# Moving the last output tile's scaled copy from VectorE to ScalarE, and reordering the waits ahead of the norm statistics on TensorE

A Trainium2 kernel in raw Bass, reviewed for correctness before it was run.

## The reference

~~~python
import jax, jax.numpy as jnp
from jax import lax
import numpy as np
import math
D_MODEL = 1024
BATCH = 1
SEQ = 512
DEPTH = 1
CTX_LEN = 256
GRID_W = 64
RET_W = D_MODEL // 2
RET_HEADS = 4
RET_HEAD_DIM = RET_W // RET_HEADS
FOURIER_W = D_MODEL - RET_W
FOURIER_GROUPS = 4
FOURIER_GROUP_DIM = FOURIER_W // FOURIER_GROUPS
MIX_W = RET_W + FOURIER_W
IN_W = 4 * RET_W + FOURIER_W
D_FF = ((8 * D_MODEL // 3 + 127) // 128) * 128
CONV_WIDTH = 3
CHUNK = 128
ROPE_BASE = 10000.0
NORM_EPS = 1e-6
N_MOD = 6
def rms_norm(x, g):
    xf = x.astype(jnp.float32)
    xf = xf * lax.rsqrt(jnp.mean(xf * xf, axis=-1, keepdims=True) + NORM_EPS)
    return xf.astype(x.dtype) * g
def modulate(h, shift, scale):
    return h * (1 + scale) + shift
def adaln(cond, w, b):
    return jnp.split(jax.nn.silu(cond) @ w + b, N_MOD, axis=-1)
def split_heads(t):
    bsz, length, _ = t.shape
    return t.reshape(bsz, length, RET_HEADS, RET_HEAD_DIM).transpose(0, 2, 1, 3).astype(jnp.float32)
def axial_rope(length):
    t = jnp.arange(length)
    row = (t // GRID_W).astype(jnp.float32)
    col = (t % GRID_W).astype(jnp.float32)
    n_freq = RET_HEAD_DIM // 4
    freqs = ROPE_BASE ** (-jnp.arange(n_freq, dtype=jnp.float32) / n_freq)
    ang = jnp.concatenate([row[:, None] * freqs, col[:, None] * freqs], axis=-1)
    return jnp.cos(ang), jnp.sin(ang)
def apply_rope(t, cos, sin):
    half = RET_HEAD_DIM // 2
    t1, t2 = t[..., :half], t[..., half:]
    return jnp.concatenate([t1 * cos - t2 * sin, t1 * sin + t2 * cos], axis=-1)
def retention_scan(q, k, v, log_gamma, init_state, strict):
    bsz, heads, length, dk = q.shape
    dv = v.shape[-1]
    n_chunks = length // CHUNK
    pos = jnp.arange(CHUNK, dtype=jnp.float32)
    diff = pos[:, None] - pos[None, :]
    mask = diff > 0 if strict else diff >= 0
    dmask = jnp.where(mask[None], jnp.exp(jnp.where(mask, diff, 0.0)[None] * log_gamma[:, None, None]), 0.0)
    qc = q.reshape(bsz, heads, n_chunks, CHUNK, dk)
    kc = k.reshape(bsz, heads, n_chunks, CHUNK, dk)
    vc = v.reshape(bsz, heads, n_chunks, CHUNK, dv)
    scores = jnp.einsum('bhncd,bhnmd->bhncm', qc, kc) * dmask[:, None]
    intra = jnp.einsum('bhncm,bhnme->bhnce', scores, vc)
    zeta = jnp.exp((CHUNK - 1 - pos)[None, :] * log_gamma[:, None])
    xi = jnp.exp((pos + 1)[None, :] * log_gamma[:, None])
    kv = jnp.einsum('bhnmd,bhnme->nbhde', kc * zeta[None, :, None, :, None], vc)
    chunk_decay = jnp.exp(CHUNK * log_gamma)[None, :, None, None]
    def step(state, kv_i):
        return state * chunk_decay + kv_i, state
    _, prev = lax.scan(step, init_state, kv)
    cross = jnp.einsum('bhncd,nbhde->bhnce', qc * xi[None, :, None, :, None], prev)
    return (intra + cross).reshape(bsz, heads, length, dv)
def context_states(h_ctx, w_in, lg_f, lg_b):
    kv = h_ctx @ w_in[:, RET_W:3 * RET_W]
    k, v = jnp.split(kv, 2, axis=-1)
    k = split_heads(k) * RET_HEAD_DIM ** -0.5
    v = split_heads(v)
    length = k.shape[2]
    m = jnp.arange(length, dtype=jnp.float32)
    w_f = jnp.exp((length - 1 - m)[None, :] * lg_f[:, None])
    w_b = jnp.exp(m[None, :] * lg_b[:, None])
    s_f = jnp.einsum('bhld,hl,bhle->bhde', k, w_f, v)
    s_b = jnp.einsum('bhld,hl,bhle->bhde', k, w_b, v)
    return s_f, s_b
def fourier_mix(f):
    bsz, length, _ = f.shape
    fg = f.reshape(bsz, length, FOURIER_GROUPS, FOURIER_GROUP_DIM).astype(jnp.float32)
    out = jnp.fft.fft2(fg, axes=(1, 3), norm="ortho").real
    return out.reshape(bsz, length, FOURIER_W).astype(f.dtype)
def token_mixer(h, w_in, w_out, lg_f, lg_b, init_f, init_b, rope):
    proj = h @ w_in
    q, k, v, g, f = jnp.split(proj, [RET_W, 2 * RET_W, 3 * RET_W, 4 * RET_W], axis=-1)
    q = split_heads(q)
    k = split_heads(k) * RET_HEAD_DIM ** -0.5
    v = split_heads(v)
    if rope is not None:
        q = apply_rope(q, *rope)
        k = apply_rope(k, *rope)
    o_f = retention_scan(q, k, v, lg_f, init_f, strict=False)
    flip = lambda t: jnp.flip(t, axis=2)
    o_b = flip(retention_scan(flip(q), flip(k), flip(v), lg_b, init_b, strict=True))
    o = o_f + o_b
    o = o * lax.rsqrt(jnp.mean(o * o, axis=-1, keepdims=True) + NORM_EPS)
    bsz, length = h.shape[0], h.shape[1]
    o = o.transpose(0, 2, 1, 3).reshape(bsz, length, RET_W).astype(h.dtype)
    ret = o * jax.nn.silu(g)
    return jnp.concatenate([ret, fourier_mix(f)], axis=-1) @ w_out
def conv_ffn(h, w_up, conv_w, conv_b, w_down, rows):
    bsz, length, _ = h.shape
    u = (h @ w_up).reshape(bsz, rows, length // rows, 2 * D_FF)
    up = jnp.pad(u, ((0, 0), (0, 0), (1, 1), (0, 0)))
    u = up[:, :, :-2] * conv_w[0] + up[:, :, 1:-1] * conv_w[1] + up[:, :, 2:] * conv_w[2] + conv_b
    a, b = jnp.split(u.reshape(bsz, length, 2 * D_FF), 2, axis=-1)
    return (jax.nn.silu(a) * b) @ w_down
def first_inputs(seed: int = 0) -> dict:
    key = jax.random.key(seed)
    ks = jax.random.split(key, 20)
    nrm = lambda k, shape, s: jax.random.normal(k, shape, jnp.float32) * s
    base = 1.0 - 2.0 ** (-5.0 - jnp.arange(RET_HEADS, dtype=jnp.float32))
    logit = jnp.log(base / (1.0 - base))
    return {
        "x": nrm(ks[0], (BATCH, SEQ, D_MODEL), 1.0),
        "c": nrm(ks[1], (BATCH, D_MODEL), 1.0),
        "ctx": nrm(ks[2], (BATCH, CTX_LEN, D_MODEL), 1.0),
        "c_ctx": nrm(ks[3], (D_MODEL,), 1.0),
        "w_ada": nrm(ks[4], (DEPTH, D_MODEL, N_MOD * D_MODEL), D_MODEL ** -0.5),
        "b_ada": nrm(ks[5], (DEPTH, N_MOD * D_MODEL), 0.02),
        "g_mix_pre": 1.0 + nrm(ks[6], (DEPTH, D_MODEL), 0.05),
        "g_mix_post": 1.0 + nrm(ks[7], (DEPTH, D_MODEL), 0.05),
        "g_ffn_pre": 1.0 + nrm(ks[8], (DEPTH, D_MODEL), 0.05),
        "g_ffn_post": 1.0 + nrm(ks[9], (DEPTH, D_MODEL), 0.05),
        "w_in": nrm(ks[10], (DEPTH, D_MODEL, IN_W), D_MODEL ** -0.5),
        "ret_decay_fwd": logit[None] + nrm(ks[11], (DEPTH, RET_HEADS), 0.1),
        "ret_decay_bwd": logit[None] + nrm(ks[12], (DEPTH, RET_HEADS), 0.1),
        "w_out": nrm(ks[13], (DEPTH, MIX_W, D_MODEL), MIX_W ** -0.5),
        "w_up": nrm(ks[14], (DEPTH, D_MODEL, 2 * D_FF), D_MODEL ** -0.5),
        "conv_w": nrm(ks[15], (DEPTH, CONV_WIDTH, 2 * D_FF), CONV_WIDTH ** -0.5),
        "conv_b": nrm(ks[16], (DEPTH, 2 * D_FF), 0.02),
        "w_down": nrm(ks[17], (DEPTH, D_FF, D_MODEL), D_FF ** -0.5),
    }
def first_block(x, c, ctx, c_ctx, w_ada, b_ada, g_mix_pre, g_mix_post, g_ffn_pre, g_ffn_post,
              w_in, ret_decay_fwd, ret_decay_bwd, w_out, w_up, conv_w, conv_b, w_down):
    seq_len = x.shape[1]
    rows = seq_len // GRID_W
    rope = axial_rope(seq_len)
    ctx_s = ctx
    for layer in range(DEPTH):
        lg_f = jax.nn.log_sigmoid(ret_decay_fwd[layer].astype(jnp.float32))
        lg_b = jax.nn.log_sigmoid(ret_decay_bwd[layer].astype(jnp.float32))
        sh_a, sc_a, gt_a, sh_f, sc_f, gt_f = [m[:, None, :] for m in adaln(c, w_ada[layer], b_ada[layer])]
        csh_a, csc_a, cgt_a, csh_f, csc_f, cgt_f = adaln(c_ctx, w_ada[layer], b_ada[layer])
        h_ctx = modulate(rms_norm(ctx_s, g_mix_pre[layer]), csh_a, csc_a)
        s_f, s_b = context_states(h_ctx, w_in[layer], lg_f, lg_b)
        h_lat = modulate(rms_norm(x, g_mix_pre[layer]), sh_a, sc_a)
        mix = token_mixer(h_lat, w_in[layer], w_out[layer], lg_f, lg_b, s_f, s_b, rope)
        x = x + gt_a * rms_norm(mix, g_mix_post[layer])
        h_ffn = modulate(rms_norm(x, g_ffn_pre[layer]), sh_f, sc_f)
        ffn = conv_ffn(h_ffn, w_up[layer], conv_w[layer], conv_b[layer], w_down[layer], rows)
        x = x + gt_f * rms_norm(ffn, g_ffn_post[layer])
        if layer + 1 < DEPTH:
            zero = jnp.zeros_like(s_f)
            mix_c = token_mixer(h_ctx, w_in[layer], w_out[layer], lg_f, lg_b, zero, zero, None)
            ctx_s = ctx_s + cgt_a * rms_norm(mix_c, g_mix_post[layer])
            h_cffn = modulate(rms_norm(ctx_s, g_ffn_pre[layer]), csh_f, csc_f)
            ffn_c = conv_ffn(h_cffn, w_up[layer], conv_w[layer], conv_b[layer], w_down[layer], 1)
            ctx_s = ctx_s + cgt_f * rms_norm(ffn_c, g_ffn_post[layer])
    return x
CONV_WIDTH_2 = D_MODEL // 2
CONV_KERNEL = 31
N_HEADS = 8
HEAD_DIM = 64
ATT_WIDTH = N_HEADS * HEAD_DIM
N_BRANCH = 2
D_FF_2 = -(-8 * D_MODEL // (3 * 256)) * 256
IN_COLS = 2 * CONV_WIDTH_2 + 3 * ATT_WIDTH + N_BRANCH * D_MODEL
Q_BLOCK = 128
EPS = 1e-6
def rmsnorm(x, g):
    xf = x.astype(jnp.float32)
    y = xf * lax.rsqrt(jnp.mean(xf * xf, axis=-1, keepdims=True) + EPS)
    return (y * g.astype(jnp.float32)).astype(x.dtype)
def layernorm(x, g, b):
    xf = x.astype(jnp.float32)
    mu = jnp.mean(xf, axis=-1, keepdims=True)
    xc = xf - mu
    y = xc * lax.rsqrt(jnp.mean(xc * xc, axis=-1, keepdims=True) + EPS)
    return (y * g.astype(jnp.float32) + b.astype(jnp.float32)).astype(x.dtype)
def causal_depthwise_conv(u, w, b):
    ch = u.shape[-1]
    y = lax.conv_general_dilated(
        u, w[:, None, :].astype(u.dtype), window_strides=(1,), padding=[(CONV_KERNEL - 1, 0)],
        dimension_numbers=("NWC", "WIO", "NWC"), feature_group_count=ch)
    return y + b
def stick_breaking_attention(q, k, v):
    s_len = q.shape[1]
    scale = 1.0 / math.sqrt(q.shape[-1])
    qf = q.astype(jnp.float32) * scale
    kf = k.astype(jnp.float32)
    vf = v.astype(jnp.float32)
    outs = []
    for start in range(0, s_len, Q_BLOCK):
        end = start + Q_BLOCK
        z = jnp.einsum("bqhd,bkhd->bhqk", qf[:, start:end], kf[:, :end])
        t_idx = start + jnp.arange(Q_BLOCK)[:, None]
        s_idx = jnp.arange(end)[None, :]
        causal = s_idx < t_idx
        log_keep = jnp.where(causal, jax.nn.log_sigmoid(-z), 0.0)
        log_after = lax.cumsum(log_keep, axis=3, reverse=True) - log_keep
        a = jnp.where(causal, jnp.exp(jax.nn.log_sigmoid(z) + log_after), 0.0)
        outs.append(jnp.einsum("bhqk,bkhd->bqhd", a, vf[:, :end]))
    return jnp.concatenate(outs, axis=1).astype(q.dtype)
def hybrid_mixer(h, w_in, conv_w, conv_b, conv_ln_g, conv_ln_b, w_conv_out, w_att_out, w_o):
    b, s, _ = h.shape
    proj = h @ w_in
    glu_in, qkv, gates = jnp.split(proj, [2 * CONV_WIDTH_2, 2 * CONV_WIDTH_2 + 3 * ATT_WIDTH], axis=-1)
    u_val, u_gate = jnp.split(glu_in, 2, axis=-1)
    u = u_val * jax.nn.sigmoid(u_gate)
    u = causal_depthwise_conv(u, conv_w, conv_b)
    u = jax.nn.silu(layernorm(u, conv_ln_g, conv_ln_b))
    y_conv = u @ w_conv_out
    qkv = qkv.reshape(b, s, 3, N_HEADS, HEAD_DIM)
    o = stick_breaking_attention(qkv[:, :, 0], qkv[:, :, 1], qkv[:, :, 2])
    y_att = o.reshape(b, s, ATT_WIDTH) @ w_att_out
    g_conv, g_att = jnp.split(gates, 2, axis=-1)
    merged = jax.nn.sigmoid(g_conv) * y_conv + jax.nn.sigmoid(g_att) * y_att
    return merged @ w_o
def swiglu_ffn(h, w_ffn_in, w_ffn_out):
    gate, up = jnp.split(h @ w_ffn_in, 2, axis=-1)
    return (jax.nn.silu(gate) * up) @ w_ffn_out
def _normal(k, shape, scale):
    return jax.random.normal(k, shape, jnp.float32) * scale
def second_inputs(seed: int = 0) -> dict:
    key = jax.random.key(seed)
    ks = jax.random.split(key, 20)
    D = D_MODEL
    return {
        "x": _normal(ks[0], (BATCH, SEQ, D), 1.0),
        "c": _normal(ks[1], (BATCH, D), 1.0),
        "ada_w": _normal(ks[2], (DEPTH, D, 6 * D), D ** -0.5),
        "ada_b": _normal(ks[3], (DEPTH, 6 * D), 0.02),
        "pre_mix_g": 1.0 + _normal(ks[4], (DEPTH, D), 0.02),
        "post_mix_g": 1.0 + _normal(ks[5], (DEPTH, D), 0.02),
        "pre_ffn_g": 1.0 + _normal(ks[6], (DEPTH, D), 0.02),
        "post_ffn_g": 1.0 + _normal(ks[7], (DEPTH, D), 0.02),
        "w_in": _normal(ks[8], (DEPTH, D, IN_COLS), D ** -0.5),
        "conv_w": _normal(ks[9], (DEPTH, CONV_KERNEL, CONV_WIDTH_2), CONV_KERNEL ** -0.5),
        "conv_b": _normal(ks[10], (DEPTH, CONV_WIDTH_2), 0.02),
        "conv_ln_g": 1.0 + _normal(ks[11], (DEPTH, CONV_WIDTH_2), 0.02),
        "conv_ln_b": _normal(ks[12], (DEPTH, CONV_WIDTH_2), 0.02),
        "w_conv_out": _normal(ks[13], (DEPTH, CONV_WIDTH_2, D), CONV_WIDTH_2 ** -0.5),
        "w_att_out": _normal(ks[14], (DEPTH, ATT_WIDTH, D), ATT_WIDTH ** -0.5),
        "w_o": _normal(ks[15], (DEPTH, D, D), D ** -0.5),
        "w_ffn_in": _normal(ks[16], (DEPTH, D, 2 * D_FF_2), D ** -0.5),
        "w_ffn_out": _normal(ks[17], (DEPTH, D_FF_2, D), D_FF_2 ** -0.5),
    }
def second_block(x, c, ada_w, ada_b, pre_mix_g, post_mix_g, pre_ffn_g, post_ffn_g, w_in, conv_w, conv_b,
              conv_ln_g, conv_ln_b, w_conv_out, w_att_out, w_o, w_ffn_in, w_ffn_out):
    c_act = jax.nn.silu(c)
    for l in range(DEPTH):
        mod = c_act @ ada_w[l] + ada_b[l]
        sh1, sc1, ga1, sh2, sc2, ga2 = [m[:, None, :] for m in jnp.split(mod, 6, axis=-1)]
        h = rmsnorm(x, pre_mix_g[l]) * (1.0 + sc1) + sh1
        y = hybrid_mixer(h, w_in[l], conv_w[l], conv_b[l], conv_ln_g[l], conv_ln_b[l],
                         w_conv_out[l], w_att_out[l], w_o[l])
        x = x + ga1 * rmsnorm(y, post_mix_g[l])
        h = rmsnorm(x, pre_ffn_g[l]) * (1.0 + sc2) + sh2
        y = swiglu_ffn(h, w_ffn_in[l], w_ffn_out[l])
        x = x + ga2 * rmsnorm(y, post_ffn_g[l])
    return x
def setup_inputs(seed=0):
    out = dict(first_inputs(seed))
    for name, value in second_inputs(seed + 1).items():
        if name != "x":
            out[name + "_2"] = value
    return out
def reference(
    x, c, ctx, c_ctx, w_ada, b_ada, g_mix_pre, g_mix_post, g_ffn_pre, g_ffn_post, w_in,
    ret_decay_fwd, ret_decay_bwd, w_out, w_up, conv_w, conv_b, w_down, c_2, ada_w_2, ada_b_2,
    pre_mix_g_2, post_mix_g_2, pre_ffn_g_2, post_ffn_g_2, w_in_2, conv_w_2, conv_b_2,
    conv_ln_g_2, conv_ln_b_2, w_conv_out_2, w_att_out_2, w_o_2, w_ffn_in_2, w_ffn_out_2,
):
    x = first_block(
        x, c, ctx, c_ctx, w_ada, b_ada, g_mix_pre, g_mix_post, g_ffn_pre, g_ffn_post, w_in,
        ret_decay_fwd, ret_decay_bwd, w_out, w_up, conv_w, conv_b, w_down,
    )
    return second_block(
        x, c_2, ada_w_2, ada_b_2, pre_mix_g_2, post_mix_g_2, pre_ffn_g_2, post_ffn_g_2, w_in_2,
        conv_w_2, conv_b_2, conv_ln_g_2, conv_ln_b_2, w_conv_out_2, w_att_out_2, w_o_2,
        w_ffn_in_2, w_ffn_out_2,
    )
_drawn_inputs = setup_inputs
def setup_inputs(seed=0):
    import zlib
    import numpy as np
    out = dict(_drawn_inputs(seed))
    spreads = {}
    factors = {'conv_b': 5.012,
     'pre_mix_g_2': 5.974,
     'post_mix_g_2': 6.766,
     'pre_ffn_g_2': 16.84,
     'post_ffn_g_2': 29.122,
     'conv_b_2': 8.0,
     'conv_ln_g_2': 29.369,
     'conv_ln_b_2': 28.141}
    for name, (base, spread) in spreads.items():
        noise = np.random.default_rng([zlib.crc32(name.encode()), seed]).standard_normal(out[name].shape)
        drawn = base * np.exp(spread * noise) if base else spread * noise
        out[name] = __import__('jax').numpy.asarray(drawn.astype(out[name].dtype))
    for name, factor in factors.items():
        out[name] = (out[name] * factor).astype(out[name].dtype)
    return out
~~~

## The kernel before

This version passed the check below.

Parts that the change does not touch are left out, as marked.

~~~python
from contextlib import ExitStack
import numpy as np
import concourse.bass as bass
from concourse import mybir
P = 128
D, L, LC = 1024, 512, 256
KT = D // P
TT, TC = L // P, LC // P
HEADS, HD = 4, 128
RET = HEADS * HD
GROUPS = 4
FF = ((8 * D // 3 + 127) // 128) * 128
FT = FF // P
ROW = 64
NH2, HD2 = 8, 64
CW = 512
CT = CW // P
TAPS = 31
EPS = 1e-6
CH = 2048
NEG = -1e30
C_Q, C_KV, C_F, C_DFT, C_G = 0, 2, 6, 9, (8, 10)
C_OUT = 11
C_UP = 15
C_DOWN = C_UP + FT
C_U = C_DOWN + 12
C_K2, C_V2, C_Q2, C_GATES = C_U + 4, C_U + 6, C_U + 8, C_U + 10
C_MERGE = C_GATES + 8
C_O = C_MERGE + 4
C_UP2 = C_O + 4
C_DOWN2 = C_UP2 + FT
N_CHUNKS = C_DOWN2 + FT // 2
ADA_FIRST = 8
ADA_W = 1024
ADA_GROUPS = 10
STEPS_UP = 24
STEPS_DOWN = STEPS_UP + FT + 12
STEPS = KT * ADA_GROUPS
VECS = [("c", KT), ("cc", KT), ("c2", KT), ("b_ada", 48), ("b_ada2", 48), ("g0", KT), ("p0", KT), ("g1", KT),
        ("p1", KT), ("g2", KT), ("p2", KT), ("g3", KT), ("p3", KT), ("cw", 3 * 2 * FT), ("cb", 2 * FT),
        ("cw2", TAPS * CT), ("cb2", CT), ("lng", CT), ("lnb", CT), ("dec", 2 * HEADS), ("mpos", 2 * TC)]
VAT = {}
# ... lines 43 to 46 left out
NV = _at
B_OUT, B_UP = 0, KT
B_DOWN = B_UP + 2 * FT
B_U = B_DOWN + KT
B_K2, B_V2, B_Q2, B_MERGE = B_U + 8, B_U + 12, B_U + 16, B_U + 20
B_O = B_MERGE + 16
B_UP2 = B_O + KT
B_DOWN2 = B_UP2 + 2 * FT
SHIFT_AT, SCALE_AT, GATE_AT = {1: 8, 2: 32, 3: 56}, {1: 16, 2: 40, 3: 64}, {0: 0, 1: 24, 2: 48, 3: 72}
PAIRS = 2 * NH2
SP_W = 11 * P
GATE_ORDER = (*range(12), "mean", 12, 13, "var", 14, 15)
HALVES = tuple(1 if j in (-1, 5, 10, 16) else 2 for j in range(-1, PAIRS + 1))
TAPS_AT = (2, 7, 4, 10, 5, 5, 7, 8, 5, 5, 7, 6)
GATE_HI_AT, GATE_LO_AT = (-1, 1, 4, 6, 8, 10, 12, 14), (0, 2, 5, 7, 9, 11, 13, 15)
SLOTS = 3
Y_BANKS = {0: (2, 3, 0, 1), 1: (2, 3, 0, 1), 2: (0, 1, 2, 3), 3: (2, 3, 0, 1)}
U_BANKS = (0, 2, 4, 2)
BAND = L + (TT - 1) * P
HALF, FOLD = L // 2, L // 2 + 2
DFT_W = 4 * FOLD
DOWN_AT = (0, 8, 14, FT)
MIX_ORDER = (4, 0, 5, 1, 6, 7, 2, 3)
def build(nc, weights, ada, ada_later, x_t, ctx_t, vecs, rope, band, pos, csd, masks, sel, x_rows, gain_row, out):
    F, R = mybir.dt.float32, mybir.dt.float32r
    ALU, ACT = mybir.AluOpType, mybir.ActivationFunctionType
    mult, add, sub = ALU.mult, ALU.add, ALU.subtract
    stack = ExitStack()
    with stack:
        KB = 1024
# ... lines 77 to 90 left out
        ACC_AT = base[0]
# ... lines 92 to 110 left out
        W_AT = base[0]
        raw, WH = fix("raw", [P, SLOTS, CH]), fix("WH", [P, SLOTS, CH], R)
        WL = over("WL", [P, SLOTS, CH], W_AT, R)
        HALF_AT = base[0]
        ada_half = fix("ada_half", [P, 2, ADA_W])
        U = base[0]
# ... lines 117 to 152 left out
        GH, GL = over("GH", [P, FT, L], U, R), over("GL", [P, FT, L], U + 44 * KB, R)
# ... lines 154 to 179 left out
        bank = [stack.enter_context(nc.psum_tensor(f"bank{i}", [P, 512], F)) for i in range(8)]
        sems = {}
        class Sems:
            def __getattr__(self, name):
                if name not in sems:
                    sems[name] = stack.enter_context(nc.semaphore(name))
                return sems[name]
        s = Sems()
        x_in = [stack.enter_context(nc.semaphore(f"x{i}_in")) for i in range(4)]
        adaf_in = [stack.enter_context(nc.semaphore(f"adaf{i}_in")) for i in range(ADA_FIRST)]
        raw_in = [stack.enter_context(nc.semaphore(f"raw{i}_in")) for i in range(SLOTS)]
        ada_in = [stack.enter_context(nc.semaphore(f"ada_half{i}_in")) for i in range(2)]
# ... lines 192 to 297 left out
        def _(act):
            A = nc.scalar.activation
            own = Chain(act, s.act_own)
            def split_hi(c, width=CH):
                slot = c % SLOTS
                act.wait_ge(raw_in[slot], 16 * (c // SLOTS) + 16)
                A(WH[:, slot, 0:width], raw[:, slot, 0:width], ACT.Copy).then_inc(s.hi_done, 1)
            def norm_hi(m, tmp, hi, width, mul_s, done_s, shift):
                for k in range(KT):
                    act.wait_ge(mul_s, m * KT + k + 1)
                    A(hi[:, k, :], tmp[:, k % 4, 0:width], ACT.Identity, bias=shift(k)).then_inc(done_s, 1)
            def inverse_root(to, mean_of, scale, ready):
                own.link(A(to, mean_of, ACT.Ln, bias=eps[:, :], scale=scale))
                A(to, to, ACT.Exp, scale=-0.5).then_inc(ready, 1)
            def pin_ln_exp():
                act.preload_act_table_set("natural_log_exp_and_others")
# ... lines 314 to 320 left out
            for k in range(0, KT, 2):
                act.wait_ge(x_in[k // 2], 16)
                A(xsq[:, k, :], xT[:, k, :], ACT.Square).then_inc(s.sq_ready, 1)
            act.wait_ge(s.stat_done, 1)
            act.wait_ge(s.const_set, 2)
            inverse_root(xroot, bank[4][:, 0:P], 1.0 / D, s.xroot_ready)
            def half_hi(c, half):
                at = slice(CH // 2 * half, CH // 2 * half + CH // 2)
                if half == 0:
                    act.wait_ge(raw_in[c], 16)
                A(WH[:, c, at], raw[:, c, at], ACT.Copy).then_inc(s.hi_done if half else s.hi_half, 1)
            for c in range(KT):
                act.wait_ge(s.mod0_sum, c + 1)
                if c >= 2:
                    act.wait_ge(s.mod0_done, c - 1)
                A(m0row[:, c % 2, :], bank[6 + c % 2][:, 0:256], ACT.Copy).then_inc(s.mod0_row, 1)
                if c == 0:
                    half_hi(0, 0)
# ... lines 339 to 355 left out
            def rope_pair(p, bank0, dst, c, of, first):
                for n in range(2):
# ... lines 358 to 360 left out
                    A(swapped[0:64, n, :], bank[bank0 + n][64:128, :], ACT.Copy)
                    A(swapped[64:128, n, :], bank[bank0 + n][0:64, :], ACT.Copy).then_inc(s.rope_swap, 1)
                for n in range(2):
                    act.wait_ge(s.rope_sum, first + 2 * p + n + 1)
                    A(dst[:, 2 * p + n, :], summed[:, n, :], ACT.Copy).then_inc(s.rope_hi, 1)
            def states_hi(p):
                act.wait_ge(s.state_done, p + 1)
                A(sH[:, :, 2 * p:2 * p + 2, :],
                  bank[3][:, :].rearrange("p (d h e) -> p d h e", d=2, h=2), ACT.Copy).then_inc(s.state_hi, 1)
            def decays(h):
                act.wait_ge(s.decay_arg, h + 1)
# ... lines 372 to 379 left out
            for d in range(2):
                for h in range(HEADS):
                    A(zeta[:, d, h, :], v("mpos", d * TC, TC), ACT.Exp,
                      scale=lg[:, 0, d * HEADS + h:d * HEADS + h + 1]).then_inc(s.zeta_exp, 1)
            act.wait_ge(s.tables_in, 32)
            A(csdH[:, :], csd_in[:, :], ACT.Copy).then_inc(s.csd_hi, 1)
            for p in range(2):
                if p:
# ... lines 388 to 392 left out
                for tt in range(TC):
                    act.wait_ge(s.kc_scaled, 2 * p + tt + 1)
                    if p:
                        act.wait_ge(s.state_done, p)
                    A(kcH[:, tt, :, :], kctmp[:, :, :], ACT.Copy).then_inc(s.kc_hi, 1)
                if p:
                    decays(0)
                act.wait_ge(s.mm_done, done(C_KV + 2 * p + 1, 2, 3))
                A(vcH[:, :, :], bank[2][:, :].rearrange("p (t e) -> p t e", t=2), ACT.Copy).then_inc(s.vc_hi, 1)
            def token_decays(h):
                if h:
                    act.wait_ge(s.cross_read, h)
                else:
                    act.wait_ge(s.places_in, 32)
                A(xi[:, 0, :], posT[:, :], ACT.Exp, scale=lg[:, 0, h:h + 1]).then_inc(s.xi_ready, 1)
                A(xi[:, 1, :], posT[:, :], ACT.Exp, scale=lg[:, 1, HEADS + h:HEADS + h + 1],
                  bias=lg[:, 2, HEADS + h:HEADS + h + 1]).then_inc(s.xi_ready, 1)
# ... lines 410 to 431 left out
            def edge(i):
# ... lines 433 to 435 left out
                A(fold[:, i % 2, :, 0], bank[2 + i % 2][:, 0:L:HALF], ACT.Copy)
                A(upper[:, i % 2, 1:HALF], bank[2 + i % 2][:, L - 1:HALF:-1], ACT.Copy).then_inc(s.f_edge, 1)
            def fold_hi(i):
                act.wait_ge(s.f_sum, i + 1)
                A(fH[:, i, :], fold[:, i % 2, :, :], ACT.Copy).then_inc(s.f_hi, 1)
            def feature_hi(g):
                act.wait_ge(s.fc_done, g + 1)
                if g >= 2:
                    transformed(act, g - 2)
                A(fcH[:, g % 2, :], bank[4 + g % 2][:, :], ACT.Copy).then_inc(s.fc_hi, 1)
            def middle_of(g):
                transformed(act, g)
                A(middle[:, g:g + 1], bank[6 if g % 2 == 0 else 2][:, 300:301], ACT.Copy).then_inc(s.middle_read, 1)
            def mix_rounded(g):
                act.wait_ge(s.mix_sum, g + 1)
                A(mixH[:, 4 + g, :], mixF[:, g % 2, :], ACT.Copy).then_inc(s.mix_hi, 1)
            def gate(i):
                act.wait_ge(s.mm_done, done(C_G[i // 2], i % 2, 2))
# ... lines 454 to 456 left out
            def gate_hi(i):
                act.wait_ge(s.g_mul, i + 1)
                A(mixH[:, i, :], scratch[:, i % 2, :], ACT.Copy).then_inc(s.mix_hi, 1)
            split_hi(C_F + 1)
            edge(0)
            fold_hi(0)
            o_root(HEADS - 1)
            split_hi(C_G[0])
            for i in (1, 2):
                edge(i)
                fold_hi(i)
            feature_hi(0)
            act.wait_ge(raw_in[C_DFT % SLOTS], 16 * (C_DFT // SLOTS) + 16)
            A(alt[:, :], raw[:, C_DFT % SLOTS, DFT_W:DFT_W + HALF + 1], ACT.Copy)
            split_hi(C_DFT, DFT_W)
            edge(3)
            fold_hi(3)
            feature_hi(1)
            middle_of(0)
            mix_rounded(0)
            split_hi(C_G[1])
            gate(0)
            gate_hi(0)
            feature_hi(2)
            feature_hi(3)
            middle_of(1)
            mix_rounded(1)
            gate(1)
            gate_hi(1)
            for g in (2, 3):
                middle_of(g)
                mix_rounded(g)
            split_hi(C_OUT)
            for i in (2, 3):
                gate(i)
                gate_hi(i)
            def out_squares(m, n, done_at):
                b = bank[Y_BANKS[m][n % 4]]
                to = sums[m][:, 0:2, :] if n == 0 else (scratch, odd_sq[m])[n % 2]
                act.wait_ge(s.mm_done, done_at)
                if n >= 3:
                    act.wait_ge(s.sq_added, 6 * m + n - 2)
                if n == 0:
                    act.wait_ge(s.gp_ready, m + 1)
                A(to[:, 0, :], b[:, :], ACT.Square).then_inc(s.yy_ready, 1)
                if n < KT - 1:
                    A(to[:, 1, :], b[:, :], ACT.Square, scale=gp[:, n:n + 1]).then_inc(s.zz_ready, 1)
            def out_phase(m, c0):
                pin_ln_exp()
                split_hi(c0 + 1)
                for p in range(4):
                    if p < 3:
                        split_hi(c0 + p + 2)
                    out_squares(m, 2 * p, done(c0 + p, 0, 2))
                    if p == 3:
                        split_hi(c0 + 5)
                    out_squares(m, 2 * p + 1, done(c0 + p, 1, 2))
            def down_phase(m, c0):
                pin_ln_exp()
                for p in range(4):
                    for j in range(3):
                        q = 3 * p + j
                        if q < 11:
                            split_hi(c0 + q + 2)
                    out_squares(m, 2 * p, done(c0 + 3 * p + 2, 0, 2))
                    if p == 3:
                        split_hi(c0 + 13)
                    out_squares(m, 2 * p + 1, done(c0 + 3 * p + 2, 1, 2))
            def y_root(m):
                act.wait_ge(s.ystat_done, m + 1)
                inverse_root(yroot, bank[4][:, 0:P], 1.0 / D, s.root_ready)
            def next_norm(m, c0):
                y_root(m - 1)
                act.wait_ge(s.sxx_ready, m + 1)
                inverse_root(xroot, sxx[:, :], 1.0 / D, s.xroot_ready)
                for k in range(KT):
                    if k == 4:
                        split_hi(c0 + 2)
                    act.wait_ge(s.norm_mul, m * KT + k + 1)
                    A(hH[:, k, :], tmp1[:, k % 4, :], ACT.Identity, bias=mod[:, SHIFT_AT[m] + k:SHIFT_AT[m] + k + 1])\
                        .then_inc(s.h_hi, 1)
            out_phase(0, C_OUT)
            next_norm(1, C_UP)
            act.preload_act_table(ACT.Silu)
            for t in range(FT):
                j = t % 2
                if t >= 2:
                    act.wait_ge(s.ffn_lo, t - 1)
                for x, tmp in enumerate((tA, tB)):
                    act.wait_ge(s.mm_done, done(C_UP + t, x, 2))
                    A(tmp[:, j, :], bank[2 * (t % 3) + x][:, :], ACT.Identity, bias=v("cb", x * FT + t),
                      scale=v("cw", 2 * FT + x * FT + t)).then_inc(s.conv_mid, 1)
                if t:
                    split_hi(C_UP + t + 2)
                act.wait_ge(s.bank_free, B_UP + 2 * t + 1)
                A(tA[:, j, :], tA[:, j, :], ACT.Silu).then_inc(s.ffn_silu, 1)
                act.wait_ge(s.ffn_mul, t + 1)
                A(GH[:, t, :], tB[:, j, :], ACT.Copy).then_inc(s.ffn_hi, 1)
            down_phase(1, C_DOWN)
            next_norm(2, C_U)
            for i in range(4):
                if i in (1, 2):
                    split_hi(C_U + i + 2)
                act.wait_ge(s.mm_done, done(C_U + i, 1, 2))
                if i >= 2:
                    act.wait_ge(s.bank_free, B_U + 2 * (i - 1))
                else:
                    act.wait_ge(s.h_lo, 3 * KT)
                A(scratch[:, i % 2, :], bank[U_BANKS[i] + 1][:, :], ACT.Sigmoid).then_inc(s.u_sig, 1)
            act.wait_ge(s.mask_in, 16)
            A(maskR[:, :, :], mask_in[:, :, :], ACT.Copy).then_inc(s.mask_ready, 1)
            for c0, ready in ((C_K2, s.k2_hi), (C_V2, None), (C_Q2, s.q2_hi)):
                for i in range(4):
# ... lines 570 to 575 left out
                    if c0 == C_K2:
                        A(k2H[:, i, :], bank[i][:, :], ACT.Copy).then_inc(ready, 1)
                    else:
                        A(q2H[:, i, :], bank[i][:, :], ACT.Copy, scale=HD2 ** -0.5).then_inc(ready, 1)
            pin_ln_exp()
            def gate_copy(i):
                act.wait_ge(s.mm_done, gate_done(i))
                A(gate_buf(i), bank[6 + GATE_ORDER.index(i) % 2][:, :], ACT.Copy).then_inc(s.gate_out, 1)
            def softplus(p):
                w = P * (p % 4 + 1)
# ... lines 586 to 590 left out
                for e in range(2):
                    act.wait_ge(s.sp_step, 4 * p + e + 1)
                    A(sptmp[:, e, 0:w], sptmp[:, e, 0:w], ACT.Exp, scale=-1.0).then_inc(s.sp_step, 1)
                for e in range(2):
                    act.wait_ge(s.sp_step, 4 * p + e + 3)
                    A(sptmp[:, e, 0:w], sptmp[:, e, 0:w], ACT.Ln, bias=1.0).then_inc(s.sp_ln, 1)
            def softplus_hi(p):
                w, at = P * (p % 4 + 1), sp_at(p)
                for e in range(2):
                    act.wait_ge(s.sp_sum, 2 * p + e + 1)
                    if p % 4 and p > 4:
                        act.wait_ge(s.arg_done, 8 * (p // 4))
                    A(spH[:, e, at:at + w], spF[p % 2][:, e, 0:w], ACT.Copy).then_inc(s.sp_hi, 1)
            def passed_hi(p):
                w, at = P * (p % 4 + 1), sp_at(p)
                for e in range(2):
                    act.wait_ge(s.arg_done, 2 * p + e + 1)
                    act.wait_ge(s.cum_sum, passed(p) - 1 + e)
                    A(spH[:, e, at + P:at + w], spF[p % 2][:, e, P:w], ACT.Copy).then_inc(s.cum_hi, 1)
            def weigh(p):
                w = P * (p % 4 + 1)
# ... lines 612 to 644 left out
            for k in range(CT):
                A(cacc[:, k, :], cacc[:, k, :], ACT.Silu, scale=v("lng", k), bias=v("lnb", k)).then_inc(s.c_silu, 1)
            for k in range(CT):
                act.wait_ge(s.c_silu, k + 1)
                A(cH[:, k, :], cacc[:, k, :], ACT.Copy).then_inc(s.c_hi, 1)
            gate_copy(15)
            def gate_sigmoids(n):
# ... lines 652 to 656 left out
            for p in range(4):
# ... lines 658 to 661 left out
                for n in (2 * p, 2 * p + 1):
                    act.wait_ge(s.mix_sum, GROUPS + n + 1)
                    A(mgH[:, n, :], scratch[:, 0, :], ACT.Copy).then_inc(s.mix_hi, 1)
            out_phase(2, C_O)
            next_norm(3, C_UP2)
            act.preload_act_table(ACT.Silu)
            for t in range(FT):
                j = t % 2
                if t:
                    split_hi(C_UP2 + t + 2)
                act.wait_ge(s.mm_done, done(C_UP2 + t, 0, 2))
                if t >= 2:
                    act.wait_ge(s.bank_free, B_UP2 + 2 * t - 2)
                A(tA[:, j, :], bank[2 * (t % 3)][:, :], ACT.Silu).then_inc(s.ffn_silu, 1)
                act.wait_ge(s.bank_free, B_UP2 + 2 * t + 2)
                A(GH[:, t, :], tB[:, j, :], ACT.Copy).then_inc(s.ffn_hi, 1)
            pin_ln_exp()
            for q in range(FT // 2 - 2):
                split_hi(C_DOWN2 + q + 2)
            for i in range(2 * TT):
                t, half = divmod(i, 2)
                act.wait_ge(s.y_done, i + 1)
                A(scratch[:, half, :], bank[i][:, :], ACT.Square, accum_out=ysum[:, i:i + 1]).then_inc(s.yy_ready, 1)
                if half:
                    act.wait_ge(s.yy_ready, 3 * KT + i + 1)
                    act.wait_ge(s.y_scaled, 3 * KT + 3 * t + 1)
                    own.link(A(yscale[:, t:t + 1], ysum[:, i:i + 1], ACT.Ln, bias=ybias[:, t:t + 1], scale=1.0 / D))
                    A(yscale[:, t:t + 1], yscale[:, t:t + 1], ACT.Exp, scale=-0.5).then_inc(s.root_ready, 1)
        @block.vector
        def _(dve):
            V = nc.vector
            TT_, TS, STT = V.tensor_tensor, V.tensor_scalar, V.scalar_tensor_tensor
            own = Chain(dve, s.dve_own)
            def split_lo(c, width=CH):
                slot = c % SLOTS
                dve.wait_ge(s.hi_done, c + 1)
                TT_(WL[:, slot, 0:width], raw[:, slot, 0:width], WH[:, slot, 0:width], sub).then_inc(s.lo_done, 1)
            def split_lo_parts(c, lead):
                slot = c % SLOTS
                dve.wait_ge(s.hi_done, c + 1)
                for q in range(4):
                    at = slice(CH // 4 * q, CH // 4 * (q + 1))
# ... lines 704 to 706 left out
            def ada_step():
# ... lines 708 to 713 left out
                if k == 0:
                    TS(ada_acc[:, :], w, c_col, None, mult).then_inc(s.ada_read, 1)
                    return
                if k == 1 and group:
# ... lines 718 to 771 left out
            for c in range(KT):
                dve.wait_ge(s.mod0_done, c + 1)
                turned = bank[6 + c % 2][:, 256:260]
                TS(mod0[:, c, :], turned[:, 0:2], v("b_ada", c), None, add)
                TS(gm[:, :, c], turned[:, 2:4], bscale[:, c:c + 1], v("g0", c), add, mult).then_inc(s.gm0_ready, 1)
                dve.wait_ge(s.gm0_ready, c + 1)
                if c == 0:
# ... lines 779 to 825 left out
            TS(lg[:, 1, :], lg[:, 0, :], -1.0, None, mult)
            TS(lg[:, 2, :], lg[:, 0, :], float(L + 1), None, mult).then_inc(s.lg_step, 1)
            dve.wait_ge(s.croot_ready, 1)
            norm_lo(0, tmpc, ctxT, LC, hcH, hcL, lambda k: mod0[:, k, 1:2], lambda k: gm[:, 1, k:k + 1],
# ... lines 830 to 940 left out
            split_lo(C_F + 1)
            half_sums(0)
            o_scale(HEADS - 1)
            half_lo(0)
            ada_step()
            split_lo(C_G[0])
            half_sums(1)
            half_lo(1)
            ada_steps(2)
            half_sums(2)
            half_lo(2)
            feature_lo(0)
            split_lo(C_DFT, DFT_W)
            ada_step()
            half_sums(3)
            half_lo(3)
            ada_step()
            feature_lo(1)
            unfold(0)
            split_lo(C_G[1])
            gate(0)
            ada_steps(2)
            feature_lo(2)
            feature_lo(3)
            unfold(1)
            gate(1)
            ada_step()
            unfold(2)
            unfold(3)
            split_lo(C_OUT)
            gate(2)
            ada_steps(2)
            gate(3)
            ada_step()
            def post_gain(m):
                at = GATE_AT[m]
                TT_(gp[:, :], mod[:, at:at + KT], v(f"p{m}", 0, KT), mult).then_inc(s.gp_ready, 1)
                dve.wait_ge(s.gp_ready, m + 1)
                TT_(gp_last[:, :], gp[:, KT - 1:KT], gp[:, KT - 1:KT], mult).then_inc(s.gp_squared, 1)
            def out_tile(m, n, free0):
                if n == KT - 1:
                    b = bank[Y_BANKS[m][n % 4]]
                    dve.wait_ge(s.yy_ready, m * KT + n + 1)
                    dve.wait_ge(s.xy_added, 6 * m + 6)
                    STT(last_xy[m][:, :], b[:, :], gp[:, n:n + 1], xT[:, n, :], mult, mult).then_inc(s.xy_ready, 1)
                    TS(yT[:, n, :], b[:, :], gp[:, n:n + 1], None, mult).then_inc(s.bank_free, 1)
                    return
                dve.wait_ge(s.zz_ready, m * (KT - 1) + n + 1)
                TS(yT[:, n, :], bank[Y_BANKS[m][n % 4]][:, :], gp[:, n:n + 1], None, mult).then_inc(s.bank_free, 1)
                xy = sums[m][:, 2, :] if n == 0 else last_xy[m][:, :]
                dve.wait_ge(s.bank_free, free0 + n + 1)
                TT_(xy, yT[:, n, :], xT[:, n, :], mult).then_inc(s.xy_ready, 1)
                if n >= 1:
                    sq = (scratch, odd_sq[m])[n % 2]
                    if n > 1:
                        dve.wait_ge(s.sq_added, 6 * m + n - 1)
                    TT_(sums[m][:, 0:2, :], sums[m][:, 0:2, :], sq[:, :, :], add).then_inc(s.sq_added, 1)
                    dve.wait_ge(s.xy_ready, m * KT + n + 1)
                    if n > 1:
                        dve.wait_ge(s.xy_added, 6 * m + n - 1)
                    TT_(sums[m][:, 2, :], sums[m][:, 2, :], xy, add).then_inc(s.xy_added, 1)
            def boundary(m, c0):
                r, r2, t = bank[4][:, :], bank[5][:, :], xsum
                def scale_y(k):
                    TT_(yT[:, k, :], yT[:, k, :], r, mult).then_inc(s.y_scaled, 1)
                def add_x(k):
                    dve.wait_ge(s.y_scaled, KT * m + k + 1)
                    TT_(xT[:, k, :], xT[:, k, :], yT[:, k, :], add).then_inc(s.x_new, 1)
                at = SCALE_AT[m + 1]
                STT(gm[:, 0, :], mod[:, at:at + KT], 1.0, v(f"g{m + 1}", 0, KT), add, mult).then_inc(s.gm_ready, 1)
                dve.wait_ge(s.root_ready, m + 1)
                dve.wait_ge(s.zstat_done, m + 1)
                own.link(TT_(t, bank[5][:, 0:P], yroot, mult))
                dve.wait_ge(s.xystat_done, m + 1)
                own.link(STT(t, bank[6][:, 0:P], 2.0, t, mult, add))
                own.link(TT_(t, t, yroot, mult))
                own.link(TT_(sxx[:, :], sxx[:, :], t, add))
                TS(sxx[:, :], sxx[:, :], 0.0, None, ALU.max).then_inc(s.sxx_ready, 1)
                dve.wait_ge(s.y_spread, m + 1)
                scale_y(0)
                scale_y(1)
                add_x(0)
                dve.wait_ge(s.gm_ready, m + 1)
                dve.wait_ge(s.x_spread, m + 2)
                at = SHIFT_AT[m + 1]
                for k in range(KT):
                    dve.wait_ge(s.x_new, KT * m + k + 1)
                    if k >= 4:
                        dve.wait_ge(s.h_lo, KT * (m + 1) + k - 3)
                    STT(tmp1[:, k % 4, :], xT[:, k, :], gm[:, 0, k:k + 1], r2, mult, mult).then_inc(s.norm_mul, 1)
                    if k < KT - 2:
                        scale_y(k + 2)
                    if k < KT - 1:
                        add_x(k + 1)
                    dve.wait_ge(s.h_hi, KT * (m + 1) + k + 1)
                    STT(hL[:, k, :], tmp1[:, k % 4, :], mod[:, at + k:at + k + 1], hH[:, k, :], add, sub)\
                        .then_inc(s.h_lo, 1)
                split_lo_parts(c0 + 2, m)
            def out_phase(m, c0, free0, after, steps=(0, 0, 0, 0)):
                post_gain(m)
# ... lines 1041 to 1069 left out
            for t in range(FT):
# ... lines 1071 to 1078 left out
                for x, (to, b, w) in enumerate(views):
                    STT(to[:, :, 0:ROW - 1], b[:, :, 1:ROW], v("cw", w + 4 * FT), to[:, :, 0:ROW - 1], mult, add)\
                        .then_inc(s.bank_free, 1)
                if t:
                    split_lo(C_UP + t + 2)
                dve.wait_ge(s.bank_free, B_UP + 2 * t + 2)
                dve.wait_ge(s.ffn_silu, t + 1)
                TT_(tB[:, j, :], tA[:, j, :], tB[:, j, :], mult).then_inc(s.ffn_mul, 1)
# ... lines 1087 to 1094 left out
            for i in range(4):
                if i in (1, 2):
                    split_lo(C_U + i + 2)
                dve.wait_ge(s.u_sig, i + 1)
                TT_(uT[:, i, :], bank[U_BANKS[i]][:, :], scratch[:, i % 2, :], mult).then_inc(s.bank_free, 2)
            conv_n = [0]
            def conv_taps(count):
                for _ in range(count):
# ... lines 1103 to 1108 left out
                    if shift == 0:
                        dve.wait_ge(s.bank_free, B_K2)
                        TS(cacc[:, k, :], uT[:, k, :], w, v("cb2", k), mult, add).then_inc(s.conv_tap, 1)
                    else:
                        dve.wait_ge(s.conv_tap, o - 3)
                        STT(cacc[:, k, shift:L], uT[:, k, 0:L - shift], w, cacc[:, k, shift:L], mult, add)\
                            .then_inc(s.conv_tap, 1)
            for c0, ready in ((C_K2, s.k2_hi), (C_V2, s.mm_done), (C_Q2, s.q2_hi)):
                for i in range(4):
# ... lines 1118 to 1130 left out
                    else:
                        ins = STT(q2L[:, i, :], bank[i][:, :], HD2 ** -0.5, q2H[:, i, :], mult, sub)
                    ins.then_inc(s.bank_free, 1)
            modulation(5, 48, 80)
            def softplus_sum(p):
# ... lines 1136 to 1258 left out
        def _(pe):
# ... lines 1260 to 1284 left out
            ALL = [(k, k) for k in range(KT)]
# ... lines 1286 to 1487 left out
                                  st == 0, st == 1, True)
                ins.then_inc(*((s.dft_done, 1) if g < GROUPS - 1 else (s.mm_done, 16)))
            def g_tile(i):
                if i % 2 == 0:
                    have(C_G[i // 2])
                if i >= 2:
                    pe.wait_ge(s.g_silu, i - 1)
                project(bank[i % 2][:, :], C_G[i // 2], i % 2, hH, hL, ALL).then_inc(s.mm_done, step(i % 2, 2))
            f_tile(0)
            o_stat(HEADS - 1)
            f_tile(1)
            f_tile(2)
            pe.wait_ge(s.csd_lo, 1)
            features(0)
            f_tile(3)
            features(1)
            have(C_DFT)
            pe.wait_ge(s.o_sum, HEADS)
            pe.wait_ge(s.mod_read, 1)
            tokens(0)
            pe.wait_ge(s.oroot_ready, HEADS)
            g_tile(0)
            features(2)
            features(3)
            pe.wait_ge(s.f_sum, GROUPS)
            tokens(1)
            g_tile(1)
            tokens(2)
            tokens(3)
            g_tile(2)
            g_tile(3)
            def early_stats(m):
                pe.wait_ge(s.sq_added, 6 * m + 6)
                token_sums(4, sums[m][:, 0, :], True, False)
                token_sums(5, sums[m][:, 1, :], True, False)
                pe.wait_ge(s.xy_added, 6 * m + 6)
                token_sums(6, sums[m][:, 2, :], True, False)
            def keep_running(m, times):
                c, still = ((C_UP, mixH[:, 7, :]), (C_U, GH[:, 10, :]), (C_UP2, q2L[:, 3, :]))[m]
                for _ in range(times):
                    mm(bank[7][:, :], wblock(c, 0, 0, P)[0], still, start=True, stop=True)
            def late_stats(m):
                have((C_UP, C_U, C_UP2)[m])
                pe.wait_ge(s.mod_read, (2, 5, 6)[m])
                early_stats(m)
                pe.wait_ge(s.yy_ready, (m + 1) * KT)
                token_sums(4, odd_sq[m][:, 0, :], False, True).then_inc(s.ystat_done, 1)
                pe.wait_ge(s.gp_squared, m + 1)
                token_sums(5, odd_sq[m][:, 0, :], False, True, gp_last[:, 0:1].to_broadcast([P, 32]))\
                    .then_inc(s.zstat_done, 1)
                keep_running(m, 2)
                pe.wait_ge(s.xy_ready, (m + 1) * KT)
                token_sums(6, last_xy[m][:, :], False, True).then_inc(s.xystat_done, 1)
                pe.wait_ge(s.const_set, 9)
                pe.wait_ge(s.root_ready, m + 1)
                spread(4, yroot).then_inc(s.y_spread, 1)
                keep_running(m, 4)
                pe.wait_ge(s.xroot_ready, m + 2)
                spread(5, xroot).then_inc(s.x_spread, 1)
                keep_running(m, 5)
            def lead(c, banks, at):
                have(c + 1)
                for k in range(KT):
                    pe.wait_ge(s.h_hi, at + k + 1)
                    for j in range(2):
                        for x in range(2):
                            wh, wl = wblock(c + j, k, P * x, P * x + P)
                            o = bank[banks[j] + x][:, :]
                            mm(o, wh, hH[:, k, :], start=(k == 0), stop=False)
                            mm(o, wl, hH[:, k, :], start=False, stop=False)
                    pe.wait_ge(s.h_lo, at + k + 1)
                    for j in range(2):
                        for x in range(2):
                            wh, wl = wblock(c + j, k, P * x, P * x + P)
                            ins = mm(bank[banks[j] + x][:, :], wh, hL[:, k, :], start=False, stop=(k == KT - 1))
                            if k == KT - 1:
                                ins.then_inc(s.mm_done, step(x, 2))
            def third(c, bank0, m):
                for k in range(KT):
                    if k == 6:
                        have(c)
                    elif k % 2 == 0:
                        pe.wait_ge(s.lo_part, 3 * m + k // 2 + 1)
                    for x in range(2):
                        wh, wl = wblock(c, k, P * x, P * x + P)
                        ins = mm3(bank[bank0 + x][:, :], wh, wl, hH[:, k, :], hL[:, k, :], k == 0, k == KT - 1)
                        if k == KT - 1:
                            ins.then_inc(s.mm_done, step(x, 2))
            def free(t):
                pe.wait_ge(s.bank_free, t - 3)
            def out_phase(m, c0, free0, src_h, src_l, ready, order=ALL):
                for p in range(4):
                    have(c0 + p)
                    for n in range(2):
# ... lines 1582 to 1616 left out
            out_phase(0, C_OUT, B_OUT, mixH, mixL, (s.mix_lo, 0), [(k, k) for k in MIX_ORDER])
            pe.wait_ge(s.bank_free, B_UP)
            lead(C_UP, (0, 2), KT)
            third(C_UP + 2, 4, 0)
            for t in range(3, FT):
                have(C_UP + t)
                for x in range(2):
                    pe.wait_ge(s.bank_free, B_UP + 2 * (t - 3) + x + 1)
                    project(bank[2 * (t % 3) + x][:, :], C_UP + t, x, hH, hL, ALL).then_inc(s.mm_done, step(x, 2))
            mod_sum(3, 2)
            down_phase(1, C_DOWN, B_DOWN, 0)
            pe.wait_ge(s.bank_free, B_U)
            lead(C_U, U_BANKS, 2 * KT)
            third(C_U + 2, U_BANKS[2], 1)
            have(C_U + 3)
            pe.wait_ge(s.bank_free, B_U + 4)
            for x in range(2):
                project(bank[U_BANKS[3] + x][:, :], C_U + 3, x, hH, hL, ALL).then_inc(s.mm_done, step(x, 2))
            def tiles_of(c0, free0):
                for i in range(4):
# ... lines 1637 to 1658 left out
            def gate_free(q):
                if q == 1:
                    pe.wait_ge(s.mod_read, 6)
                if q < 2:
                    return
# ... lines 1664 to 1688 left out
            def scores(p):
                a, x = divmod(p, 4)
                j, w = 3 - x, P * (x + 1)
                if p == 0:
                    pe.wait_ge(s.bank_free, B_Q2 + 2)
                elif p == 1:
                    pe.wait_ge(s.bank_free, B_MERGE)
                else:
                    pe.wait_ge(s.at_exp, 2 * p - 2)
# ... lines 1698 to 1773 left out
            Q = FT // 2
# ... lines 1775 to 1847 left out
def kernel(x, c, ctx, c_ctx, w_ada, b_ada, g_mix_pre, g_mix_post, g_ffn_pre, g_ffn_post, w_in,
# ... lines 1849 to 1870 left out
    arrays = {"weights": stream, "ada": ada, "ada_later": ada_later, "x_t": feature_major(x, L), "ctx_t": feature_major(ctx, LC),
              "vecs": vecs, "rope": rope, "band": band, "pos": pos, "csd": csd, "masks": masks,
              "sel": np.tile(np.eye(32, dtype=np.float32), (4, 1))}
    arrays = {k: np.ascontiguousarray(a) for k, a in arrays.items()}
    nc = bacc.Bacc("TRN2", target_bir_lowering=False, num_devices=1, dynamic_dma_scratch_size=1024)
    args = {k: nc.dram_tensor(k, a.shape, mybir.dt.float32, kind="ExternalInput").ap() for k, a in arrays.items()}
    out = nc.dram_tensor("out_t", (L, D), mybir.dt.float32, kind="ExternalOutput").ap()
    x_rows = nc.dram_tensor("x_rows", (L, D), mybir.dt.float32, kind="Internal").ap()
    gain_row = nc.dram_tensor("gain_row", (D,), mybir.dt.float32, kind="Internal").ap()
# ... lines 1880 to 1883 left out
~~~

## The change

At the end of each output projection the path from the last tile to the norm statistics is serial, so the change shortens it. ScalarE now writes the gain-scaled copy of the last tile into `yT`, right after its square, and VectorE is left with one fused product that also releases the bank. The counters `zz_ready` and `xy_ready` are renumbered for eight and seven increments per phase. TensorE starts the early sums without first waiting for the next weight chunk or the modulation read; those waits now stand just before the filler matmuls that need them.

~~~diff
--- before.py
+++ after.py
@@ -500,8 +500,10 @@
                     act.wait_ge(s.gp_ready, m + 1)
                 A(to[:, 0, :], b[:, :], ACT.Square).then_inc(s.yy_ready, 1)
                 if n < KT - 1:
                     A(to[:, 1, :], b[:, :], ACT.Square, scale=gp[:, n:n + 1]).then_inc(s.zz_ready, 1)
+                else:
+                    A(yT[:, n, :], b[:, :], ACT.Copy, scale=gp[:, n:n + 1]).then_inc(s.zz_ready, 1)
             def out_phase(m, c0):
                 pin_ln_exp()
                 split_hi(c0 + 1)
                 for p in range(4):
@@ -979,14 +981,13 @@
                 TT_(gp_last[:, :], gp[:, KT - 1:KT], gp[:, KT - 1:KT], mult).then_inc(s.gp_squared, 1)
             def out_tile(m, n, free0):
                 if n == KT - 1:
                     b = bank[Y_BANKS[m][n % 4]]
-                    dve.wait_ge(s.yy_ready, m * KT + n + 1)
+                    dve.wait_ge(s.zz_ready, m * KT + n + 1)
                     dve.wait_ge(s.xy_added, 6 * m + 6)
-                    STT(last_xy[m][:, :], b[:, :], gp[:, n:n + 1], xT[:, n, :], mult, mult).then_inc(s.xy_ready, 1)
-                    TS(yT[:, n, :], b[:, :], gp[:, n:n + 1], None, mult).then_inc(s.bank_free, 1)
+                    STT(last_xy[m][:, :], b[:, :], gp[:, n:n + 1], xT[:, n, :], mult, mult).then_inc(s.bank_free, 1)
                     return
-                dve.wait_ge(s.zz_ready, m * (KT - 1) + n + 1)
+                dve.wait_ge(s.zz_ready, m * KT + n + 1)
                 TS(yT[:, n, :], bank[Y_BANKS[m][n % 4]][:, :], gp[:, n:n + 1], None, mult).then_inc(s.bank_free, 1)
                 xy = sums[m][:, 2, :] if n == 0 else last_xy[m][:, :]
                 dve.wait_ge(s.bank_free, free0 + n + 1)
                 TT_(xy, yT[:, n, :], xT[:, n, :], mult).then_inc(s.xy_ready, 1)
@@ -994,9 +995,9 @@
                     sq = (scratch, odd_sq[m])[n % 2]
                     if n > 1:
                         dve.wait_ge(s.sq_added, 6 * m + n - 1)
                     TT_(sums[m][:, 0:2, :], sums[m][:, 0:2, :], sq[:, :, :], add).then_inc(s.sq_added, 1)
-                    dve.wait_ge(s.xy_ready, m * KT + n + 1)
+                    dve.wait_ge(s.xy_ready, m * (KT - 1) + n + 1)
                     if n > 1:
                         dve.wait_ge(s.xy_added, 6 * m + n - 1)
                     TT_(sums[m][:, 2, :], sums[m][:, 2, :], xy, add).then_inc(s.xy_added, 1)
             def boundary(m, c0):
@@ -1526,18 +1527,18 @@
                 c, still = ((C_UP, mixH[:, 7, :]), (C_U, GH[:, 10, :]), (C_UP2, q2L[:, 3, :]))[m]
                 for _ in range(times):
                     mm(bank[7][:, :], wblock(c, 0, 0, P)[0], still, start=True, stop=True)
             def late_stats(m):
-                have((C_UP, C_U, C_UP2)[m])
-                pe.wait_ge(s.mod_read, (2, 5, 6)[m])
                 early_stats(m)
                 pe.wait_ge(s.yy_ready, (m + 1) * KT)
                 token_sums(4, odd_sq[m][:, 0, :], False, True).then_inc(s.ystat_done, 1)
                 pe.wait_ge(s.gp_squared, m + 1)
                 token_sums(5, odd_sq[m][:, 0, :], False, True, gp_last[:, 0:1].to_broadcast([P, 32]))\
                     .then_inc(s.zstat_done, 1)
+                pe.wait_ge(s.hi_done, (C_UP, C_U, C_UP2)[m] + 1)
+                pe.wait_ge(s.mod_read, (2, 5, 6)[m])
                 keep_running(m, 2)
-                pe.wait_ge(s.xy_ready, (m + 1) * KT)
+                pe.wait_ge(s.bank_free, (B_UP, B_U, B_UP2)[m])
                 token_sums(6, last_xy[m][:, :], False, True).then_inc(s.xystat_done, 1)
                 pe.wait_ge(s.const_set, 9)
                 pe.wait_ge(s.root_ready, m + 1)
                 spread(4, yroot).then_inc(s.y_spread, 1)
~~~

## The check

The check is the build for the chip, then a run in the instruction-level simulator with its race detector on. The run must end, and the outputs must be finite and agree with the reference within bounds. The ways it can end:

A. it passes
B. a data race: two accesses to the same memory (SBUF, PSUM or DRAM) that nothing orders, a PSUM bank conflict among them
C. a semaphore race: a wait that different increments can meet, or an increment or clear that is not ordered with a wait and can change what the wait sees
D. deadlock or hang: instructions wait on each other for ever, whether the build finds the cycle, the simulator stops, or the run times out
E. NaN or inf turns up in an output or on the way
F. wrong values: finite, but they differ from the reference by more than the check allows
G. a read of memory that was never written or still holds another tile's data, or an access out of bounds
H. the build refuses the kernel: no space, an operand or instruction that the hardware rules do not allow, or a check of the builder such as low-precision accumulation
I. the chip stops the program with an error

## The review, before the run

**`zz_ready`.** ScalarE is the only writer shown. It used to add 7 per phase; the new `else` branch makes it 8. The waits are now `m * KT + n + 1`, so tile 0 of phase 1 waits for 9 and tile 7 of phase 2 for 24. Each value is met by exactly the matching tile.

**`xy_ready`.** Tile 7 no longer increments it, so each phase adds 7. The wait for n = 1..6 is `m * (KT - 1) + n + 1`, for example 14 for n = 6 in phase 1, which is correct. The other visible reader, in `late_stats`, has moved to `bank_free`.

**`bank_free`.** Tile 7 still adds one, now on the STT. B_UP = B_OUT + 8, B_U = B_DOWN + 8 and B_UP2 = B_O + 8, so the wait on `(B_UP, B_U, B_UP2)[m]` is met exactly when the STT has written `last_xy[m]`. That orders the read in `token_sums(6, last_xy[m]...)`.

**Last PSUM bank.** ScalarE reads it twice (Square, Copy). VectorE's STT waits for the second read through `zz_ready`, so the engines never meet on the bank. Release follows the STT, so `lead` cannot overwrite it while ScalarE reads.

**`yT[:, 7, :]`.**
- The reader is `scale_y(7)`, after VectorE's tile 7 wait.
- The previous phase's `add_x(7)` precedes `post_gain(m)` on VectorE. ScalarE waited for `gp_ready, m + 1` at n = 0, so the write-after-read is closed.
- If `yT` overlays another buffer, the write now follows the last `mm_done` and `sq_added` 6m+5. It used to follow `xy_added` 6m+6. Only VectorE's work around tile 6 lies in that window, and nothing shown there reads `yT[:, 7]`.

**`gp`.** ScalarE's new late read is finished before VectorE passes tile 7, so the next `post_gain` cannot overwrite it early.

**`last_xy`.** The STT still waits for `xy_added, 6 * m + 6`, so tile 6's product has been added first.

**Early sums without the old waits.** They write banks 4, 5 and 6 and read `sums[m]`.
- `sq_added` 6m+6 comes from VectorE tile 6, which waited for `zz_ready`. All earlier VectorE and ScalarE reads of those banks (features, unfold, FFN, gate copies) are therefore behind it.
- The modulation wait belongs to bank 7: `gate_free` asks for `mod_read` 6 only at q = 1, and gate q sits in bank `6 + q % 2`. `keep_running` writes bank 7 and still follows that wait. The modulation read itself is in omitted lines, so the bank is inferred.

**Weights for the filler.** `keep_running` uses `wblock(...)[0]`, taken to be the high part in `WH`, so `hi_done` c + 1 suffices. ScalarE splits C_UP at p = 2 of the out phase (11 + 4 = 15) and C_U at q = 10 of the down phase. `lead` still calls `have(c + 1)` before it reads the low part.

**Deadlock.** The new ScalarE Copy has no wait of its own. TensorE's waits need only VectorE tile 7 and the chunk split, and neither shown path waits for `late_stats`. Moving waits later on TensorE adds no cycle.

**Operands and numerics.** Copy with an immediate scale is already used for `q2H`, and Square with the same `gp[:, n:n + 1]` scale. The Trainium skill's ScalarE page allows scale as a `[128,1]` pointer and lists copy in every table set, so the pinned set holds. The product is the same fp32 scaling as before.

**Least trust:** the `mod_read` move, because modulation's bank is not visible, and then Copy with a tensor scale, which the visible code has not used before. Hidden users of `zz_ready` or `xy_ready` would also hurt, but the visible arithmetic is complete.

A 0.87, B 0.05, C 0.01, D 0.02, E 0.005, F 0.015, G 0.005, H 0.02, I 0.005

Forecast: A.

## The result

The version passed the check. It also gave the right result on a Trainium2 chip.

## Which parts matter

Each of these was run through the same check:

- the change without its part at lines 983 to 988 (from `dve.wait_ge(s.yy_ready, m * KT + n + 1)`) of the kernel before: failed with a data race ("PsumBankConflict: PSUM bank conflict (core 0): DVE READ(bank1) and the earlier Activation READ(bank1) both use PSUM bank 1, partitions 0-31, and nothing orders them: the earlier instruction is Activation instruction #179 and engine DVE is only synchronized with Activation instructions through #178. Two engines may not access one 2048-byte PSUM bank within the same 32-partition quadrant at the same time, reads included and whether or not their bytes overlap (here partitions 0-127 on Activation and 0-127 on DVE): the bank is one single-ported RAM per parti")
- the change without its part at lines 998 to 998 (from `dve.wait_ge(s.xy_ready, m * KT + n + 1)`) of the kernel before: deadlocked ("DeadlockException: Deadlock detected! / simulate(): machine quiescent with 45 timeline(s) still parked — deadlock: /   core 0 I-1335: parked on SemWait { wait: SyncWait { sync_type: semaphore, id: 121, ant_name: Some("mm_done"), wait_mode: sem_ge_imm, wait_value: Some(673), wait_reg: None }, receive_overhead_ns: 8 }")
- the change without its part at lines 1538 to 1539 (from `keep_running(m, 2)`) of the kernel before: failed with a data race ("PsumBankConflict: PSUM bank conflict (core 0): PE WRITE(bank7) and the earlier DVE READ(bank7) both use PSUM bank 7, partitions 0-31, and nothing orders them: the earlier instruction is DVE instruction #291 and engine PE is only synchronized with DVE instructions through #289. Two engines may not access one 2048-byte PSUM bank within the same 32-partition quadrant at the same time, reads included and whether or not their bytes overlap (here partitions 0-127 on DVE and 0-127 on PE): the bank is one single-ported RAM per partition and the hardware does not")

## Why

**The last tile's bank.** In phase 0 the last tile sits in `Y_BANKS[0][7 % 4]`, which is bank 1. ScalarE now reads it twice, for the Square and for the new `A(yT[:, n, :], b[:, :], ACT.Copy, scale=gp[:, n:n + 1]).then_inc(s.zz_ready, 1)`. VectorE's product must come after the second read, and `dve.wait_ge(s.zz_ready, m * KT + n + 1)` makes it do so.

The run that kept the old lines 983 to 988 decides this. There the one ScalarE counter that VectorE waited for at tile 7 was `yy_ready`, which the Square raises, and the check reported DVE READ(bank1) against an Activation READ(bank1) with nothing ordering them. Both sides were reads, and that was enough. The message names no phase; bank 1 is the last tile's bank in phase 0 and again in phase 1.

**`zz_ready`.** Each of the three phases now adds 8. Tile n of phase m makes increment 8m + n + 1, and the new wait asks for that number. With the old `m * (KT - 1) + n + 1`, tile 0 of phase 1 would ask for 8, which tile 7 of phase 0 already supplies. That slip alone was not run; the run above held it together with the other old lines.

**`xy_ready`.** Tile 7 no longer raises it, so each phase adds 7 and the wait is `m * (KT - 1) + n + 1`. With the old line 998, phase 0 still passes, because its waits reach only 7. In phase 1, tiles 0 and 1 bring the count to 9.

VectorE then stands at tile 1's wait for 10, and increment 10 belongs to tile 2's product, later on the same engine. VectorE waits for itself. That run deadlocked; the parked wait it printed is on `mm_done`.

**Releasing the last sum.** `last_xy[m]` is now published by the STT's `bank_free`. TensorE waits for `(B_UP, B_U, B_UP2)[m]`, each eight above its phase's start, so the wait is met only after tile 7. Keeping `xy_ready, (m + 1) * KT` would ask for 8 in phase 0, where only 7 exist. TensorE would stop before `xystat_done`, which VectorE needs in `boundary`. That slip by itself was not run.

**Bank 7.** `keep_running` writes `bank[7]`. In the run without the part at lines 1538 to 1539, neither the old nor the new `mod_read` wait was present; the `hi_done` wait was missing too, and the old `xy_ready` wait stood after `keep_running(m, 2)`. The check reported PE WRITE(bank7) against an earlier DVE READ(bank7). The read is VectorE's and comes after tile 6's sums, while ScalarE raises `hi_done` for C_UP already at p = 2 of the out phase, so it is the `mod_read` wait that could move down past the early sums, but not past `keep_running(m, 2)`.

**`yT[:, 7, :]`.** ScalarE waits for `gp_ready` m + 1 at n = 0. VectorE raises it after `boundary(m - 1)`, whose last trip waited for `x_new` of `add_x(7)`. `scale_y(7)` of the same phase comes after VectorE's `zz_ready` wait. No run breaks either alone; the run with the old lines 983 to 988 dropped that tile 7 `zz_ready` wait as well, but its report names the bank.

**Not settled.** No run takes away the `hi_done` wait alone, so its need is open: the split of that chunk stands earlier in ScalarE's program than the Square of tile 7, whose `yy_ready` TensorE has already waited for. The argument that `hi_done` is enough rests on `wblock(...)[0]` being the high part. That banks 4, 5 and 6 are free before the early sums is shown by the full pass and by `sq_added`, not by a separate run. The evidence gives no timing.

## On a chip

For this version the chip run was also right, so little is left open on its values. In general, the Trainium skill's ScalarE page says that a function missing from the active table set gives wrong, smooth-looking results with no fault; it lists copy in every set, which covers the new `ACT.Copy` under `pin_ln_exp()`. Nothing shown says whether the change saves time on the chip.

## The review in hindsight

The forecast was right. Three steps decided it: counting `zz_ready` at 8 and `xy_ready` at 7 per phase, noting that ScalarE now reads the last bank twice before VectorE, and tying the `mod_read` wait to bank 7. Each touches a run with a part left out, though no run isolated the `zz_ready` count.

The bank 7 point was marked as inferred, from `gate_free` asking for `mod_read` 6 at q = 1 and gates living in `bank 6 + q % 2`. The run without the part at lines 1538 to 1539 supports it: the conflict is a VectorE read of bank 7 against a TensorE write.

The doubt over Copy with a tensor scale is closed by the passing check and the chip run. The review argued the `yT[:, 7, :]` ordering through `add_x(7)` preceding `post_gain(m)`. The `x_new` wait in the last trip of `boundary` also shows that the addition has finished.

## What to carry to other kernels

When an instruction moves to another engine, recount every semaphore whose increments per phase change, and test the waits in the second phase as well as the first: here the old `xy_ready` waits of line 998 could be met in phase 0 and not in phase 1. A second reader of a PSUM bank on another engine needs its own ordering, because two reads of one 32-partition quadrant already count as a conflict in the check and, by the Trainium skill's PSUM page, on the chip. When a wait is moved later, look for every read and write that relied on it, also through later signals, and keep it in front of the first.
